# A change to a kernel

A Trainium2 kernel in raw Bass. Each change is traced through the code before it is run; then its result is given, and at the end why.

## The inputs

From the reference program:

~~~python
D_MODEL = 1024
BATCH = 1
SEQ = 512
DEPTH = 2
GRID_W = 64
CTX_LEN = 256
EPS = 1e-6
LN_EPS = 64e-5
MIX_W = D_MODEL
CHUNK = 128
A_GROUPS = 4
A_WIDTH = MIX_W // 2
A_GDIM = A_WIDTH // A_GROUPS
B_HEAD = 64
B_WIDTH = MIX_W // 2
B_HEADS = B_WIDTH // B_HEAD
DECAY_LORA = 64
AAA_LORA = 64
GATE_LORA = 128
C_WIDTH = MIX_W
C_HEADS = 4
C_HEAD = C_WIDTH // C_HEADS
QKV_BLOCK = 4
C_CHUNK = 128
D_FF = 2816
N_EVEN = (DEPTH + 1) // 2
N_ODD = DEPTH // 2
AB_IN = 2 * A_WIDTH + 3 * B_WIDTH + 2 * DECAY_LORA + 2 * AAA_LORA + GATE_LORA
C_IN = 2 * C_WIDTH + 4 * C_HEADS
_first_inputs = first_inputs
_narrow_inputs = first_inputs
DN_HEADS = 4
DN_DK = 128
DN_DV = 128
DN_QK = DN_HEADS * DN_DK
DN_V = DN_HEADS * DN_DV
DN_CONV = 5
CHUNK_2 = 64
N_DIR = 2
CF_WIDTH = 512
CF_CONV = 31
N_BRANCH = 2
D_IN = sum(SIZES)
_drawn_inputs = setup_inputs
def setup_inputs(seed=0):
    out = dict(first_inputs(seed))
    for name, value in second_inputs(seed + 1).items():
        if name != "x":
            out[name + "_2"] = value
    return out
def setup_inputs(seed=0):
    import zlib
    import numpy as np
    out = dict(_drawn_inputs(seed))
    spreads = {}
    factors = {'dn_norm_w_2': 3.445,
     'cf_conv_b_2': 8.0,
     'cf_ln_w_2': 5.789,
     'cf_ln_b_2': 8.0,
     'gate_b_2': 8.0}
    for name, (base, spread) in spreads.items():
        noise = np.random.default_rng([zlib.crc32(name.encode()), seed]).standard_normal(out[name].shape)
        drawn = base * np.exp(spread * noise) if base else spread * noise
        out[name] = __import__('jax').numpy.asarray(drawn.astype(out[name].dtype))
    for name, factor in factors.items():
        out[name] = (out[name] * factor).astype(out[name].dtype)
    return out
~~~

## The kernel

This version passes the check below. Parts that the changes do not touch are left out, as marked.

~~~python
from contextlib import ExitStack, contextmanager
import math
import concourse.bass as bass
from concourse import mybir
F32 = mybir.dt.float32
F32R = mybir.dt.float32r
U32 = mybir.dt.uint32
ALU = mybir.AluOpType
ACT = mybir.ActivationFunctionType
AX = mybir.AxisListType.X
P = 128
D = 1024
KD = D // P
CTX, LAT = 256, 512
T = CTX + LAT
DFF = 2816
KF = DFF // P
EPS = 1e-6
LN_EPS = 64e-5
RC = 64
# ... lines 21 to 23 left out
SLOTS = 4
ROWS, COLS = 8, 64
# ... lines 26 to 39 left out
    before = [s < t, s > t]
# ... lines 41 to 78 left out
class Signal:
    def __init__(self, sem):
        self.sem = sem
        self.seen = {}
    def due(self, who, n=1):
        self.seen[who.name] = k = self.seen.get(who.name, 0) + n
# ... lines 85 to 87 left out
    def skip(self, who, n):
        self.seen[who.name] = self.seen.get(who.name, 0) + n
class Engine:
    def __init__(self, name, e):
        self.name, self.e, self.turn, self.per = name, e, None, {}
        self.items = 0
        self.also = {}
        self.tiles = 0
    def wait_ge(self, sig, n=1):
        self.e.wait_ge(sig.sem, sig.due(self, n))
    @contextmanager
    def repeat(self, n, per):
        if n == 1:
            yield 0
            return
        with self.e.Fori(0, n) as i:
            before = {s: s.seen.get(self.name, 0) for s in SIGNALS}
            self.turn, self.per = i, per
            yield i
            self.turn = None
        for s in SIGNALS:
            got = s.seen.get(self.name, 0) - before[s]
            assert got == per.get(s, 0), (self.name, s.label, got, per.get(s, 0))
            s.seen[self.name] = before[s] + got * n
# ... lines 112 to 115 left out
def build(nc, A, out, ctx):
    SIGNALS.clear()
    V, S, G, M = nc.vector, nc.scalar, nc.gpsimd, nc.tensor
    def signal(name):
        q = Signal(ctx.enter_context(nc.semaphore(name)))
        q.label = name
        SIGNALS.append(q)
        return q
    def sb(name, n):
        return ctx.enter_context(nc.sbuf_tensor(name, [P, n], F32))
    def parts_at(name, n, before=0):
# ... lines 127 to 133 left out
    ring, ring_low = [], []
# ... lines 135 to 144 left out
    hlT = h_low[:, :].rearrange("p (k t) -> p k t", k=KD)
# ... lines 146 to 151 left out
    HH_FFN, WH_FFN = 21808, 28720
    hh_ffn = tiles8(parts_at("h_high_ffn", A8, HH_FFN))
    wh_ffn = [parts_at(f"w_high_ffn{i}", D, WH_FFN + D * i)[:, :] for i in range(SLOTS)]
# ... lines 155 to 161 left out
    banks = ctx.enter_context(nc.psum_tensor("bank", [P, 8 * 512], F32))
    psum = [banks[:, 512 * i:512 * i + 512] for i in range(8)]
    class Room:
        def __init__(self, at=0, end=ARENA, where=arena):
# ... lines 166 to 170 left out
    def cols(name, at=0, n=1):
        return vec[:, COL[name] + at:COL[name] + at + n]
    BOTH = [(0, CTX), (CTX, LAT)]
    LATENT = [(CTX, LAT)]
    def bank_of(pair, seg):
        return psum[2 * pair + (seg[0] == 0)][:, 0:seg[1]]
    landed = [signal(f"block_landed{i}") for i in range(SLOTS)]
    item_done = signal("block_used")
# ... lines 179 to 188 left out
    dve_step = signal("dve_step")
# ... lines 190 to 193 left out
    split_ready = signal("split_ready")
# ... lines 195 to 205 left out
    def link(e, step, ins):
        ins.then_inc(step.sem, 1)
        e.wait_ge(step)
    def loaded(e, n):
        e.e.wait_ge(extra_in.sem, 16 * n)
    def phase(e):
        if e.name != "sp":
            e.e.drain().then_inc(phase_done.sem, 1)
        e.wait_ge(phase_done, 4)
    def weights_sp(sp, w, n, start=0):
        def one(src, slot):
            sp.wait_ge(item_done)
            sp.e.dma_start(ring[slot][:, :], src).then_inc(landed[slot].sem, 16)
# ... lines 219 to 227 left out
    def split_pool(pool, n, high, start):
        pool.items = start
        for i in range(SLOTS):
            landed[i].seen["pool"] = 16 * ((start - i + SLOTS - 1) // SLOTS)
        def one(j):
            slot = (start + j) % SLOTS
            w, wh = ring[slot][:, :], high[slot]
            pool.wait_ge(landed[slot], 16)
            pool.e.sem_inc(block_seen.sem, 1)
            link(pool, pool_step, G.tensor_scalar(wh, w, 1.0, 0.0, ALU.mult, ALU.add))
            G.tensor_tensor(ring_low[slot][:, :], w, wh.bitcast(F32), ALU.subtract).then_inc(split_ready.sem, 1)
        turns = n // SLOTS
        with pool.repeat(turns, {pool_step: SLOTS, **{landed[i]: 16 for i in range(SLOTS)}}):
            for j in range(SLOTS):
                one(j)
        for j in range(turns * SLOTS, n):
            one(j)
    def split_product_pe(pe, n, high, xh, xl, segs):
        def one(tile, slot):
            pe.wait_ge(tile_read)
            pe.wait_ge(split_ready)
            landed[slot].skip(pe, 16)
            wl, wh = ring_low[slot], high[slot]
# ... lines 251 to 255 left out
            ins.then_inc(item_done.sem, 1)
# ... lines 257 to 265 left out
    def part(t, at=0):
        return lambda k, seg: t[:, k, seg[0] - at:seg[0] - at + seg[1]]
    block_starts = {}
    def product_pe(pe, n, rhs, segs, parts=(8,), loop=True, last_part=None):
        def one(tile, item):
            pe.wait_ge(tile_read)
            done = 0
            for b, nk in enumerate(parts):
                slot = (item + b) % SLOTS
                pe.wait_ge(landed[slot], 16)
# ... lines 276 to 282 left out
                ins.then_inc(item_done.sem, 1)
# ... lines 284 to 295 left out
    def tiles_act(act, n, evict, per=1, loop=True):
        def one(i, j):
            act.wait_ge(item_done, per)
# ... lines 299 to 323 left out
    def rms_dve(dve, segs, rt, scale, eps=EPS):
# ... lines 325 to 333 left out
        at = (i * KD + k) * 2 + (seg[0] == 0)
# ... lines 335 to 369 left out
    ADA_GROUPS, ADA_FIRST = 2 * 6 * D // 512, 2 * D // 512
    ada_rows = [arena[:, T + 512 * q:T + 512 * q + 512] for q in range(2)]
    cs = small[:, 0:16].rearrange("p (s k) -> p k s", s=2)
    def ada_pe(pe):
        def products(g, q):
            for k in range(KD):
                slot = (pe.items + k // 2) % SLOTS
                if k % 2 == 0:
                    pe.wait_ge(landed[slot], 16)
                ins = M.matmul(psum[2 + q][0:2, :], cs[:, k, :], ring[slot][:, (k % 2) * 512:(k % 2) * 512 + 512],
                               start=(k == 0), stop=(k == KD - 1))
                if k % 2:
                    ins.then_inc(item_done.sem, 1)
# ... lines 383 to 398 left out
        items, turns = pe.items, (ADA_GROUPS - 2 - ADA_FIRST) // 2
# ... lines 400 to 403 left out
        pe.items = items + 8 * turns
# ... lines 405 to 407 left out
    def ada_act(act, groups):
        with act.repeat(groups // 2, {item_done: 8}):
            for q in range(2):
                act.wait_ge(item_done, 4)
                S.activation(ada_rows[q][0:2, :], psum[2 + q][0:2, :], ACT.Identity).then_inc(made_act.sem, 1)
# ... lines 413 to 464 left out
        at = (0 if seg[0] == 0 else CTX + 1) + tap
        return raw[p][:, at:at + seg[1]]
    def mixer_ab_in_pe(pe):
        block_starts["ab"] = pe.items
        pe.wait_ge(split_ready, 4)
        for j in range(4):
            landed[(pe.items + j) % SLOTS].skip(pe, 16)
        for t in range(6):
            if t >= 2:
                pe.wait_ge(room_pe)
            for k in range(KD):
                slot = (pe.items + k // 2) % SLOTS
                at = slice((k % 2) * 512, (k % 2) * 512 + 512)
                wh, wl = wh_ab[slot][:, at], ring_low[slot][:, at]
                xh, xl = part(hh_ab)(k, (t * P, P)), part(hlT)(k, (t * P, P))
                for x, w, first, last in ((xh, wh, k == 0, False), (xh, wl, False, False), (xl, wh, False, k == KD - 1)):
                    ins = M.matmul(psum[4 + t % 2][:, :], x, w, start=first, stop=last)
                if t == 5 and k % 2:
                    ins.then_inc(item_done.sem, 1)
# ... lines 484 to 487 left out
    def mixer_ab_in_act(act):
        for t in range(6):
            if t < 5:
                act.wait_ge(prod_act)
            else:
                act.wait_ge(item_done, 4)
# ... lines 494 to 506 left out
        for i in range(12):
            act.wait_ge(item_done)
# ... lines 509 to 630 left out
    def lora_act(act):
        for pair in range(6):
            act.wait_ge(values_turned)
            slot, at = pair // 2, 512 * (pair % 2)
# ... lines 635 to 649 left out
    def lora_dve(dve):
# ... lines 651 to 666 left out
        for j in range(4):
# ... lines 668 to 671 left out
            V.scalar_tensor_tensor(t, t, cols("b_rk", j), rT[:, j, :], ALU.mult, ALU.mult).then_inc(bonus_made.sem, 1)
# ... lines 673 to 709 left out
    def four(bank, at=0):
# ... lines 711 to 720 left out
    def rwkv_pe(pe):
# ... lines 722 to 804 left out
        def outputs(i, d):
# ... lines 806 to 811 left out
            for j in range(4):
                y = psum[6][:, 256 + 64 * j:256 + 64 * j + 64]
                for lhs, rhs, first, last in ((GT[d][:, j, chunk_at(d, i)], ST[d][:, j, :], True, False),
                                              (SC1[i % 2][d][:, j, 1, :], VTOK[n][:, j, :], False, False),
                                              (SC0[i % 2][:, d, j, :], RS[:, d, j, :], False, True)):
                    for h in HALF:
                        M.matmul(y[h, :], lhs[h, :], rhs[h, :], start=first, stop=last)
            for j in range(4):
                st = psum[6][:, 64 * j:64 * j + 64]
                for lhs, rhs, first in ((kdT[d][:, j, chunk_at(d, i)], VTOK[n][:, j, :], True),
                                        (bT[d][:, j, chunk_at(d, i)], RS[:, d, j, :], False)):
                    for h in HALF:
                        ins = M.matmul(st[h, :], lhs[h, :], rhs[h, :], start=first, stop=not first)
# ... lines 825 to 863 left out
    def rwkv_act(act):
        def exps(i):
            for d in range(2):
# ... lines 867 to 869 left out
                S.activation(EM[d][:, :, 1 - d:65 - d], g, ACT.Exp, scale=-RDECAY)
                S.activation(PM[:, d], g, ACT.Exp, scale=RDECAY).then_inc(exps_ready.sem, 1)
        def keep_turned(i, s):
            act.wait_ge(turned)
            S.activation(XT[i % 2][:, 2 * s:2 * s + 2], psum[4][:, 256 * s:256 * s + 256]
                         .rearrange("p (j d t) -> p j d t", j=2, d=2), ACT.Identity).then_inc(xt_ready.sem, 1)
        def keep_half(s):
            act.wait_ge(p_done)
            S.activation(PS[:, s].rearrange("p d j t -> p d (j t)"), pair(s, 0, P), ACT.Identity)\
                .then_inc(p_ready.sem, 1)
        def keep_five(done, ready, d):
            act.wait_ge(done)
            S.activation(RS[:, d], four(psum[5], 256 * d), ACT.Identity).then_inc(ready.sem, 1)
        def keep_tokens(i, which):
            act.wait_ge(tok_done)
            for d in range(2):
                ins = S.activation((kdT, bT)[which][d][:, :, chunk_at(d, i)], four(TOKENS[which], 256 * d),
                                   ACT.Identity)
# ... lines 888 to 986 left out
    def rwkv_out_pe(pe):
        pe.wait_ge(made)
        for j in range(4):
            pe.wait_ge(tile_read)
            for n in range(NCH):
                bank, at = (psum[2 * (j % 2) + 1], n * RC) if n < 4 else (psum[2 * (j % 2)], (n - 4) * RC)
                for h in HALF:
                    ins = M.matmul(bank[h, at:at + RC], yacc[h, n, j, :], ident64[h], start=True, stop=True)
            ins.then_inc(prod_act.sem, 1)
    def rwkv_out_act(act):
        act.wait_ge(ms_ready)
        S.activation(ystat[:, 48:96], ystat[:, 48:96], ACT.Sqrt).then_inc(root_ready.sem, 1)
        for j in range(4):
            act.wait_ge(prod_act)
            for seg in BOTH:
                ins = S.activation(GT[1][:, j, seg[0]:seg[0] + seg[1]], bank_of(j % 2, seg), ACT.Identity,
                                   bias=cols("b_ln_b", j), scale=cols("b_ln_g", j))
            ins.then_inc(tile_read.sem, 1)
    def rwkv_out_dve(dve):
# ... lines 1006 to 1010 left out
        link(dve, dve_step, V.tensor_tensor(y, y, spread(0), ALU.subtract))
# ... lines 1012 to 1028 left out
    def keep(dst, segs, func=ACT.Identity):
# ... lines 1030 to 1046 left out
    hf = froom.take(KF * T).rearrange("p (k t) -> p k t", k=KF)
    grid = [froom.take((ROWS + 2) * (COLS + 2)).rearrange("p (r c) -> p r c", c=COLS + 2) for _ in range(2)]
    line = [froom.take(CTX + 2) for _ in range(2)]
    bside = [froom.take(T) for _ in range(2)]
    conv = [froom.take(T) for _ in range(2)]
    froom.at = HH_FFN
    fsq = froom.take(KD * T).rearrange("p (k t) -> p k t", k=KD)
    frt = froom.take(T)
    conv_ready, gelu_ready, pair_free = signal("conv_ready"), signal("gelu_ready"), signal("pair_free")
    assert froom.at <= WH_FFN
    def ffn_pe(pe, layer, segs):
        block_starts["ffn", layer] = pe.items
# ... lines 1059 to 1065 stand in the diff
        return grid[q][:, dy:dy + ROWS, dx:dx + COLS]
    def ffn_act(act, layer, segs):
        lo, hi = segs[0][0], segs[-1][0] + segs[-1][1]
        with act.repeat(KF // 2, {item_done: 4, conv_ready: 2, pair_free: 2}) as t:
            for q in range(2):
                act.wait_ge(item_done)
                act.wait_ge(pair_free)
                par = (act.tiles + 2 * q) % 2
                for seg in segs:
                    if seg[0]:
                        ins = S.activation(grid_at(q, 1, 1), bank_of(par, seg).rearrange("p (r c) -> p r c", c=COLS),
                                           ACT.Identity)
                    else:
                        ins = S.activation(line[q][:, 1:1 + CTX], bank_of(par, seg), ACT.Identity)
                ins.then_inc(tile_read.sem, 1)
                act.wait_ge(item_done)
                for seg in segs:
                    ins = S.activation(bside[q][:, seg[0]:seg[0] + seg[1]], bank_of(1 - par, seg), ACT.Identity)
                ins.then_inc(tile_read.sem, 1)
                act.wait_ge(conv_ready)
                S.activation(conv[q][:, lo:hi], conv[q][:, lo:hi], ACT.Gelu_apprx_tanh,
                             bias=vec[:, bass.ds(t * 2 + (COL["ffn_conv_b"] + KF * layer + q), 1)])\
                    .then_inc(gelu_ready.sem, 1)
        act.tiles += 2 * KF
        act.wait_ge(pair_free, 2)
    def ffn_dve(dve, layer, segs):
        for q in range(2):
            V.memset(grid[q], 0.0)
            link(dve, dve_step, V.memset(line[q], 0.0))
        dve.e.sem_inc(pair_free.sem, 2)
        lo, hi = segs[0][0], segs[-1][0] + segs[-1][1]
        taps = [(dy, dx) for dy in (1, 0, 2) for dx in (0, 1, 2)]
        with dve.repeat(KF // 2, {tile_read: 4, dve_step: 18, gelu_ready: 2}) as t:
            for q in range(2):
                w = lambda dy, dx: vec[:, bass.ds(t * 2 + (COL["ffn_conv"] + KF * (9 * layer + 3 * dy + dx) + q), 1)]
                dve.wait_ge(tile_read, 2)
                for n, (dy, dx) in enumerate(taps):
                    for seg in segs:
                        y = conv[q][:, seg[0]:seg[0] + seg[1]]
                        if seg[0]:
                            y, a = y.rearrange("p (r c) -> p r c", c=COLS), grid_at(q, dy, dx)
                        elif dy == 1:
                            a = line[q][:, dx:dx + CTX]
                        else:
                            continue
                        if n == 0:
                            ins = V.tensor_scalar(y, a, w(dy, dx), None, ALU.mult)
                        else:
                            ins = V.scalar_tensor_tensor(y, a, w(dy, dx), y, ALU.mult, ALU.add)
                    if n < 8:
                        link(dve, dve_step, ins)
                    else:
                        ins.then_inc(conv_ready.sem, 1)
                dve.wait_ge(gelu_ready)
# ... lines 1120 to 1125 stand in the diff
    tall = lambda r, w: r.take(KD * w).rearrange("p (k t) -> p k t", k=KD)
    xmT, xcT, zT, kqT = tall(mroom, T), tall(mroom, T), tall(mroom, LAT), tall(mroom, LAT)
    vtk = mroom.take(NC6 * D).rearrange("p (c f) -> p c f", c=NC6)
    hacc = mroom.take(NL * D).rearrange("p (c f) -> p c f", c=NL)
    ktk = h_all[:, :].rearrange("p (c f) -> p c f", c=NC6)
    mmask = mroom.take(5 * P)
    incl128 = [mmask[:, 0:P], mmask[:, P:2 * P]]
    neg128 = [mmask[:, 2 * P:3 * P], mmask[:, 3 * P:4 * P]]
    diag4 = mmask[:, 4 * P:5 * P]
    gcols = mroom.take(1)
# ... lines 1136 to 1156 left out
    def mlstm_in_pe(pe):
        block_starts["mlstm"] = pe.items
        for n, segs in ((8, BOTH), (8, LATENT), (1, BOTH)):
            split_product_pe(pe, n, wh_m, part(hh_m), part(hlT), segs)
    def mlstm_in_act(act):
        def evict(i, p):
            for seg in BOTH:
                ins = S.activation(xmT[:, i, seg[0]:seg[0] + seg[1]], bank_of(p, seg), ACT.Identity)
            return ins
        tiles_act(act, 8, evict, loop=False)
        for k in range(KD):
            act.wait_ge(to_act)
            S.activation(xcT[:, k, :], xcT[:, k, :], ACT.Silu, bias=cols("c_conv_b", k))
        tiles_act(act, 8, lambda i, p: S.activation(zT[:, i, :], bank_of(p, LATENT[0]), ACT.Sigmoid), loop=False)
        loaded(act, 9)
        def gates(i, p):
            for seg in BOTH:
                a, b = seg[0], seg[0] + seg[1]
                S.activation(RA[0:64, a:b], bank_of(p, seg)[0:64], ACT.Identity, bias=gcols[0:64, 0:1])
                ins = S.activation(RX[64:128, a:b], bank_of(p, seg)[64:128], ACT.Identity, bias=gcols[64:128, 0:1])
# ... lines 1177 to 1191 left out
    def mlstm_in_dve(dve):
        for k in range(KD):
            dve.wait_ge(tile_read)
            shift3_dve(dve, xmT[:, k, :], xcT[:, k, :], lambda tap: cols("c_conv", 8 * tap + k), BOTH, dve_step)\
                .then_inc(to_act.sem, 1)
        tile_read.skip(dve, 9)
    def mlstm_mid_pe(pe):
        for n in range(KD):
# ... lines 1200 to 1211 left out
            for m in range(2):
                ins = M.matmul(psum[2 * p + m][:, :], w[:, P * m:P * m + P], xcT[:, n, CTX:T], start=True, stop=True)
# ... lines 1214 to 1217 left out
        for c in range(NC6):
            for i, r in enumerate((RA, RW, RX, RK)):
# ... lines 1220 to 1227 left out
    def mlstm_mid_act(act):
        r = slice(0, 64)
        act.wait_ge(to_act)
        link(act, act_step, S.activation(RW[r, :], RX[r, :], ACT.Abs))
        S.activation(RW[r, :], RW[r, :], ACT.Exp, scale=-1.0).then_inc(to_dve.sem, 1)
        act.wait_ge(to_act)
        S.activation(RW[r, :], RW[r, :], ACT.Ln).then_inc(to_dve.sem, 1)
        for n in range(KD):
            for what, scale in (("v", 1.0), ("k", C_SCALE)):
                act.wait_ge(prod_act)
                p, dst = act.tiles % 2, vtk if what == "v" else ktk
                S.activation(dst[:, 0:2, P * n:P * n + P], psum[2 * p + 1][:, 0:256].rearrange("p (c f) -> p c f", c=2),
                             ACT.Identity, scale=scale)
                S.activation(dst[:, 2:6, P * n:P * n + P], psum[2 * p][:, :].rearrange("p (c f) -> p c f", c=4),
                             ACT.Identity, scale=scale).then_inc(tile_read.sem, 1)
# ... lines 1243 to 1245 left out
            S.activation(qstage(n), psum[2 * p][:, :], ACT.Identity)
            S.activation(kqT[:, n, :], psum[2 * p + 1][:, :], ACT.Identity, scale=C_SCALE).then_inc(tile_read.sem, 1)
            act.tiles += 1
        act.wait_ge(to_act)
        S.activation(RW[r, :], RW[r, :], ACT.Exp, scale=-1.0)
        S.activation(RX[r, :], RX[r, :], ACT.Exp, scale=-1.0)
        S.activation(mrow[r, 12:18], mrow[r, 12:18], ACT.Exp, scale=-1.0)
        S.activation(RK[r, :], RK[r, :], ACT.Exp).then_inc(made_act.sem, 1)
    C_SCALE = 1.0 / 16.0
    def qstage(n):
        return xmT[:, n, CTX:T]
    def mlstm_mid_dve(dve):
        r = slice(0, 64)
# ... lines 1259 to 1276 left out
        link(dve, dve_step, V.scalar_tensor_tensor(RB[r, :], RX[r, :], 0.0, RW[r, :], ALU.min, ALU.subtract))
        for c in range(NC6):
            for d, q in enumerate((slice(0, 32), slice(32, 64))):
# ... lines 1280 to 1285 left out
        link(dve, dve_step, V.tensor_tensor(RA[r, :], RA[r, :], RB[r, :], ALU.subtract))
        for i in range(NC6):
            for d, q in enumerate((slice(0, 32), slice(32, 64))):
# ... lines 1289 to 1307 left out
        link(dve, dve_step, V.tensor_tensor(chunks(RW), chunks(RK), per(0), ALU.subtract))
        link(dve, dve_step, V.tensor_tensor(RX[r, :], RB[r, :], RK[r, :], ALU.add))
        link(dve, dve_step, V.tensor_tensor(mrow[r, 12:18], mrow[r, 6:12], mrow[r, 0:6], ALU.subtract))
        link(dve, dve_step, V.tensor_copy(RM[r, :], RK[r, :]))
        V.tensor_tensor(chunks(RK), chunks(RA), per(6), ALU.subtract).then_inc(to_act.sem, 1)
# ... lines 1313 to 1319 left out
    def mlstm_scan_pe(pe):
        def first(u):
# ... lines 1322 to 1353 left out
        for u in range(len(UNITS) + 1):
            if u < len(UNITS):
                first(u)
# ... lines 1357 to 1360 left out
    def mlstm_scan_act(act):
        def first(u):
# ... lines 1363 to 1366 left out
            S.activation(kwb[u % 2], ktk[:, c, 256 * h:256 * h + 256], ACT.Identity, scale=ctk[:, c, 3, d, h:h + 1])\
                .then_inc(made_act.sem, 1)
            if c >= 2:
                act.wait_ge(to_act)
                S.activation(eb[u % 2], tb[u % 2], ACT.Exp, bias=ctk[:, c, 0, d, h:h + 1], scale=-1.0)\
                    .then_inc(to_dve.sem, 1)
        def second(u):
            i, d, h = UNITS[u]
            c = mchunk(d, i)
            if c >= 2:
                act.wait_ge(prod_read)
                S.activation(t1b[u % 2], psum[4 * (u % 2) + 1][:, 256:512], ACT.Identity,
                             scale=ctk[:, c, 1, d, h:h + 1]).then_inc(to_dve.sem, 1)
        for u in range(len(UNITS) + 1):
            if u < len(UNITS):
                first(u)
# ... lines 1383 to 1385 left out
    def mlstm_scan_dve(dve):
        seen = set()
        def first(u):
# ... lines 1389 to 1393 left out
            V.tensor_tensor(tb[u % 2], b[:, P:2 * P], neg128[d], ALU.subtract).then_inc(to_act.sem, 1)
            dve.wait_ge(to_dve)
            V.tensor_tensor(stb[u % 2], b[:, 0:P], eb[u % 2], ALU.mult).then_inc(made.sem, 1)
        def second(u):
# ... lines 1398 to 1401 left out
            if c >= 2:
                dve.e.sem_inc(prod_read.sem, 1)
# ... lines 1404 to 1414 left out
            if c >= 2:
# ... lines 1416 to 1418 left out
                if (c, h) in seen:
                    ins = V.scalar_tensor_tensor(dst, t1b[u % 2], den[:, 1:2], dst, ALU.mult, ALU.add)
                else:
                    seen.add((c, h))
                    ins = V.tensor_scalar(dst, t1b[u % 2], den[:, 1:2], None, ALU.mult)
            link(dve, unit_read, ins)
        for u in range(len(UNITS) + 1):
            if u < len(UNITS):
                first(u)
# ... lines 1428 to 1500 left out
    def delta_split_act(act, ready, high):
        for k in range(KD):
            if ready:
                act.wait_ge(to_act)
            S.activation(high[:, k, :], hT[:, k, CTX:T], ACT.Identity).then_inc(to_dve.sem, 1)
# ... lines 1506 to 1519 left out
    def delta_in_act(act, l):
        act.wait_ge(to_act)
        link(act, act_step, S.activation(gl, gx, ACT.Abs))
        link(act, act_step, S.activation(gl, gl, ACT.Exp, scale=-1.0))
        S.activation(gl, gl, ACT.Ln, bias=ones[:, 0:1]).then_inc(to_dve.sem, 1)
# ... lines 1525 to 1527 left out
        for i in range(13):
            if i < 12:
                act.wait_ge(item_done)
# ... lines 1531 to 1574 left out
    def delta_norm_dve(dve):
        for r in range(2):
# ... lines 1577 to 1579 left out
            scale = (float(P), P * EPS) if r == 0 else (1.0, EPS)
# ... lines 1581 to 1614 left out
    def delta_turn_dve(dve):
# ... lines 1616 to 1618 left out
        V.tensor_tensor(kdc, Gt, Gc, ALU.subtract).then_inc(to_act.sem, 1)
# ... lines 1620 to 1626 left out
    def delta_scan_pe(pe):
        B = [[psum[4 * d + i] for i in range(4)] for d in range(2)]
        for i in range(NL):
# ... lines 1630 to 1659 left out
            for d in range(2):
                pe.wait_ge(made)
                for h in range(4):
                    hs = slice(P * h, P * h + P)
# ... lines 1664 to 1666 left out
        delta_through.skip(pe, 2)
    def delta_scan_act(act):
        B = [[psum[4 * d + i] for i in range(4)] for d in range(2)]
        for i in range(NL):
            for d in range(2):
                act.wait_ge(prod_act)
                S.activation(QD[d], B[d][0][:, :].rearrange("p (h t) -> p h t", h=4), ACT.Exp)
                S.activation(DM[d], B[d][0][:, :].rearrange("p (h t) -> p h t", h=4), ACT.Identity)\
                    .then_inc(to_dve.sem, 1)
            for d in range(2):
                c = i if d == 0 else NL - 1 - i
                act.wait_ge(to_act)
                for h in range(4):
                    ins = S.activation(DM[d][:, h, :], DM[d][:, h, :], ACT.Exp, bias=gx[:, c, 4 * d + h:4 * d + h + 1])
                ins.then_inc(to_dve.sem, 1)
            for lv in range(1, 7):
                for d in range(2):
                    act.wait_ge(prod_act)
                    S.activation(PMd[d], B[d][0][:, :].rearrange("p (h t) -> p h t", h=4), ACT.Identity)\
                        .then_inc(made_act.sem, 1)
    def delta_scan_dve(dve):
# ... lines 1688 to 1691 left out
        for i in range(NL):
            for d in range(2):
                c = i if d == 0 else NL - 1 - i
                at = slice(P * c, P * c + P)
# ... lines 1696 to 1709 left out
            for lv in range(7):
                for d in range(2):
# ... lines 1712 to 1718 left out
                    if lv < 6:
                        link(dve, dve_step, V.tensor_tensor(XD[d], XD[d], B[d][1], ALU.subtract))
                        dve.e.sem_inc(made.sem, 1)
                    if lv <= 4:
                        for q in range(4):
                            at = slice(32 * q, 32 * q + 32)
                            ins = V.transpose(XTd[d][at, :, at], XD[d][at, :, at])
                        ins.then_inc(made.sem, 1)
                    else:
                        if lv < 6:
                            dve.wait_ge(prod)
                        V.tensor_tensor(XTd[d], XTd[d], B[d][2], ALU.subtract).then_inc(made.sem, 1)
# ... lines 1731 to 1737 left out
                    elif lv == 5:
                        V.tensor_tensor(RHd[d], vtok2[:, c], RHd[d], ALU.subtract)
# ... lines 1740 to 1754 left out
    def branch_pe(pe, l):
        block_starts["branch", l] = pe.items
        pe.wait_ge(made)
        split_product_pe(pe, 28, wh_d, part(hh_b, CTX), part(hlT), LATENT)
    def branch_act(act, l):
        delta_split_act(act, False, hh_b)
        for i in range(4):
            act.wait_ge(item_done)
            if i >= 2:
                act.wait_ge(val_used)
            S.activation(sgb[i % 2], bank_of(act.tiles % 2, LATENT[0]), ACT.Sigmoid).then_inc(tile_read.sem, 1)
            act.wait_ge(item_done)
            S.activation(vbb[i % 2], bank_of((act.tiles + 1) % 2, LATENT[0]), ACT.Identity).then_inc(tile_read.sem, 1)
            act.tiles += 2
        val_used.skip(act, 2)
        tiles_act(act, 4, lambda i, p: S.activation(zbT[:, i, :], bank_of(p, LATENT[0]), ACT.Silu), loop=False)
        tiles_act(act, 16, lambda i, p: S.activation(gatesT[:, i, :], bank_of(p, LATENT[0]), ACT.Sigmoid,
                                                     bias=cols("gate_b", 16 * l + i)), loop=False)
    def branch_dve(dve, l):
        delta_split_dve(dve, hh_b, lambda k: hlT[:, k, CTX:T]).then_inc(made.sem, 1)
# ... lines 1775 to 1777 left out
        for i in range(4):
# ... lines 1779 to 1782 left out
            w = lambda tap: cols("cf_conv", 4 * (31 * l + tap) + i)
            link(dve, dve_step, V.tensor_scalar(y, cpad[i][:, 0:LAT], w(0), cols("cf_conv_b", 4 * l + i),
# ... lines 1785 to 1787 left out
        tile_read.skip(dve, 20)
# ... lines 1789 to 1793 left out
    def join_pe(pe):
# ... lines 1795 to 1807 left out
        blocks_before.append(pe.items)
        for n in range(KD):
            slot = pe.items % SLOTS
            if n >= 2:
                pe.wait_ge(joined)
            pe.wait_ge(landed[slot], 16)
            for b, src in enumerate((zaT, ccT)):
                for k in range(4):
                    ins = M.matmul(psum[2 * (n % 2) + b][:, :], ring[slot][:, P * (4 * b + k):P * (4 * b + k) + P],
                                   src[:, k, :], start=(k == 0), stop=(k == 3))
            ins.then_inc(item_done.sem, 1)
            pe.items += 1
        joined.skip(pe, 2)
        pe.wait_ge(made)
        for n in range(KD):
            slot = pe.items % SLOTS
            if n >= 2:
                pe.wait_ge(joined)
            pe.wait_ge(landed[slot], 16)
            for k in range(KD):
                ins = M.matmul(psum[n % 2][:, :], ring[slot][:, P * k:P * k + P], ymixT[:, k, :],
                               start=(k == 0), stop=(k == KD - 1))
            ins.then_inc(item_done.sem, 1)
            pe.items += 1
        joined.skip(pe, 2)
    def join_act(act, l):
# ... lines 1834 to 1840 left out
        for j in range(4):
            S.activation(ccT[:, j, :], ccT[:, j, :], ACT.Silu, bias=cols("cf_ln_b", 4 * l + j),
                         scale=cols("cf_ln_w", 4 * l + j)).then_inc(to_dve.sem, 1)
        item_done.skip(act, 16)
    def join_dve(dve, l):
        item_done.seen[dve.name] = SLOTS + blocks_before[l]
# ... lines 1847 to 1850 left out
        ins = V.tensor_tensor(ccT, ccT, spread, ALU.subtract)
# ... lines 1852 to 1866 left out
        for h in range(4):
            dve.wait_ge(prod)
            V.scalar_tensor_tensor(zaT[:, h, :], psum[h][:, :], cols("dn_norm", l), zaT[:, h, :], ALU.mult, ALU.mult)
# ... lines 1870 to 1879 left out
        for n in range(KD):
            tile_ready(dve)
            link(dve, joined, V.tensor_tensor(xT[:, n, CTX:T], xT[:, n, CTX:T], psum[n % 2][:, :], ALU.add))
            dve.e.sem_inc(to_act.sem, 1)
    def tile_ready(dve):
        dve.wait_ge(item_done)
    def final_dve(dve):
        rms_dve(dve, LATENT, drt, 1.0 / D)
        for k in range(KD):
            V.scalar_tensor_tensor(hT[:, k, CTX:T], xT[:, k, CTX:T], cols("final_w", k), drt[:, CTX:T],
# ... lines 1890 to 1892 left out
    def _(e):
# ... lines 1894 to 1904 left out
        weights_sp(sp, A["ab_out"], SLOTS)
        e.dma_start(xT, A["x_in"]).then_inc(moved.sem, 16)
        phase(sp)
        weights_sp(sp, A["ab_out"], 8, start=SLOTS)
        weights_sp(sp, A["ffn_up0"], 2 * KF)
        weights_sp(sp, A["ffn_down0"], 24)
        weights_sp(sp, A["c_in"], SLOTS)
# ... lines 1912 to 1914 left out
        weights_sp(sp, A["c_in"], 17, start=SLOTS)
        weights_sp(sp, A["c_out"], 8)
        weights_sp(sp, A["ffn_up1"], 2 * KF)
        weights_sp(sp, A["ffn_down1"], 24)
        for l in range(2):
            weights_sp(sp, A[f"d_in{l}"], SLOTS)
# ... lines 1921 to 1923 left out
            weights_sp(sp, A[f"d_in{l}"], 16, start=SLOTS)
# ... lines 1925 to 1929 left out
        e.dma_start(out, hT[:, :, CTX:T]).then_inc(stored.sem, 16)
        sp.wait_ge(stored, 16)
    @block.tensor
    def _(e):
        pe = Engine("pe", e)
        e.sem_inc(item_done.sem, SLOTS)
# ... lines 1936 to 1954 left out
        ffn_pe(pe, 0, BOTH)
# ... lines 1956 to 1958 left out
        phase(pe)
        mlstm_in_pe(pe)
        phase(pe)
        mlstm_mid_pe(pe)
        phase(pe)
        mlstm_scan_pe(pe)
        phase(pe)
        mlstm_out_pe(pe)
        phase(pe)
        product_pe(pe, 8, lambda k, seg: zT[:, k, :], LATENT)
# ... lines 1969 to 1975 stand in the diff
        for l in range(2):
            rms_pe(pe, lambda k: hT[:, k, :], KD, LATENT)
            phase(pe)
            delta_in_pe(pe, l)
            phase(pe)
            delta_norm_pe(pe)
            phase(pe)
            delta_turn_pe(pe)
            phase(pe)
            delta_scan_pe(pe)
# ... lines 1986 to 1989 left out
        rms_pe(pe, lambda k: hT[:, k, :], KD, LATENT)
        phase(pe)
    @block.scalar
    def _(e):
        act = Engine("act", e)
        e.sem_inc(tile_read.sem, 2)
        item_done.skip(act, SLOTS)
        act.wait_ge(inputs_in, 48)
        S.activation(small[:, 0:16], cols("c", 0, 16), ACT.Silu).then_inc(made_act.sem, 1)
# ... lines 1999 to 2019 left out
        ffn_act(act, 0, BOTH)
# ... lines 2021 to 2025 left out
        mlstm_in_act(act)
        phase(act)
        mlstm_mid_act(act)
        phase(act)
        mlstm_scan_act(act)
        phase(act)
        mlstm_out_act(act)
        phase(act)
        tiles_act(act, 8, keep_squared(lambda k: xmT[:, k, :], lambda k: ysq1[:, k, :], LATENT), loop=False)
        root_act(act, LATENT, mrt)
# ... lines 2036 to 2042 stand in the diff
        phase(act)
        for l in range(2):
            rms_act(act, lambda k: xT[:, k, :], lambda k: hT[:, k, :], KD, LATENT, drt, added=l > 0)
            delta_split_act(act, True, hh_d)
            phase(act)
            delta_in_act(act, l)
            phase(act)
            delta_norm_act(act)
            phase(act)
            delta_turn_act(act)
# ... lines 2053 to 2058 left out
        rms_act(act, lambda k: xT[:, k, :], lambda k: hT[:, k, :], KD, LATENT, drt, added=True)
        phase(act)
    @block.vector
    def _(e):
        dve = Engine("dve", e)
        tile_read.skip(dve, 2)
# ... lines 2065 to 2082 left out
        tile_read.skip(dve, 8)
# ... lines 2084 to 2086 left out
        split_dve(dve, BOTH, hh_ffn, to_dve)
        phase(dve)
        ffn_dve(dve, 0, BOTH)
        V.drain().then_inc(made.sem, 1)
        tile_read.skip(dve, 8)
# ... lines 2092 to 2096 left out
        mlstm_in_dve(dve)
        phase(dve)
        mlstm_mid_dve(dve)
        phase(dve)
        mlstm_scan_dve(dve)
        phase(dve)
        mlstm_out_dve(dve)
        phase(dve)
        tile_read.skip(dve, 8)
        residual_dve(dve, LATENT, lambda k: xmT[:, k, :], mrt, 2)
# ... lines 2107 to 2113 stand in the diff
        phase(dve)
        for l in range(2):
            prenorm_dve(dve, LATENT, drt, cols("norm_w", 8 * l, 8))
            delta_split_dve(dve, hh_d, lambda k: hl_d[:, k, :])
            phase(dve)
            delta_in_dve(dve, l)
            phase(dve)
            delta_norm_dve(dve)
            phase(dve)
            delta_turn_dve(dve)
# ... lines 2124 to 2132 left out
    def _(e):
        pool = Engine("pool", e)
        def phases(n):
            for _ in range(n):
                phase(pool)
        phases(1)
        split_pool(pool, 23, wh_ab, block_starts["ab"])
        phases(3)
        rwkv_pool(pool)
        phases(3)
        split_pool(pool, 2 * KF, wh_ffn, block_starts["ffn", 0])
# ... lines 2144 to 2150 stand in the diff
            split_pool(pool, 16, wh_d, block_starts["delta", l])
            phases(4)
            split_pool(pool, 28, wh_d, block_starts["branch", l])
            phases(1)
        phases(1)
def tiles_of(w, n=P):
    import numpy as np
    k, m = w.shape
    return np.ascontiguousarray(w.reshape(k // P, P, m // n, n).transpose(2, 1, 0, 3)).reshape(m // n, P, -1)
def lay_out(I):
    import numpy as np
    r = lambda a: np.asarray(a).reshape(-1, P)
    rows = {"c": np.concatenate([r(I["c"]), r(I["c_ctx"])]), "ada_b": r(I["ada_b"]), "mix_pre": r(I["norm_mix_pre"]),
            "mix_post": r(I["norm_mix_post"]), "ffn_pre": r(I["norm_ffn_pre"]), "ffn_post": r(I["norm_ffn_post"]),
            "ffn_conv": r(I["ffn_conv"]), "ffn_conv_b": r(I["ffn_conv_b"]), "norm_w": r(I["norm_w_2"]),
# ... lines 2166 to 2205 left out
    for l in range(2):
        L[f"ada_w{l}"] = np.ascontiguousarray(I["ada_w"][l].reshape(4, 2, P, 12, 512).transpose(3, 0, 2, 1, 4))\
            .reshape(48, P, 2 * 512)
        up = I["ffn_up"][l].reshape(D, 2, KF, P).transpose(0, 2, 1, 3).reshape(D, 2 * DFF)
# ... lines 2210 to 2217 left out
def kernel(**inputs):
# ... lines 2219 to 2223 left out
    for name, a in lay_out({n: np.asarray(v) for n, v in inputs.items()}).items():
# ... lines 2225 to 2232 left out
~~~

## The check

Each version is built for the chip and then run in the instruction-level simulator with its race detector on. The run must end, and the outputs must be finite and agree with the reference within bounds. A version can fail by a data race, a semaphore race, a deadlock, NaN or inf, wrong values, a read of memory that it has not written, or a refusal by the build. The simulator fills memory that was never written with NaN and refuses most reads of bytes that still belong to an earlier tile. The race detector takes semaphore waits and drains, with what follows from them, as order. Queue order serves between TensorE's matmuls and transposes, except in the row-tile case below; on another engine it does not order a compute instruction's write after an earlier compute instruction's read, whatever the distance. It also counts as data races, when nothing orders them, two engines on one PSUM bank and 32-partition quadrant, reads included; two matmuls from different row tiles of one tiling mode into one bank and quadrant; and two Pool instructions in which different Q7 cores both read or both write the same 16 partitions, the cores being counted from each operand's start partition. A wait on an engine's compute instruction covers its earlier compute instructions. Most reads of SBUF or PSUM bytes last written under another tensor's name are refused, padding included.

## Change 1, to the kernel above

~~~diff
--- before.py
+++ after.py
@@ -1059,7 +1059,8 @@
         split_product_pe(pe, 2 * KF, wh_ffn, part(hh_ffn), part(hlT), segs)
     def ffn_down_pe(pe, layer, segs):
         rhs = lambda k, seg: hf[:, k, seg[0]:seg[0] + seg[1]]
-        pe.e.wait_ge(pair_free.sem, layer * (KF + 2) + 2 + 16)
+        if not layer:
+            pe.e.wait_ge(pair_free.sem, 2 + 16)
         product_pe(pe, 1, rhs, segs, parts=(8, 8, 6), last_part=made)
         product_pe(pe, KD - 1, rhs, segs, parts=(8, 8, 6))
     def grid_at(q, dy, dx):
@@ -1120,6 +1121,88 @@
                 k = hf[:, bass.ds(t * 2 + q, 1), lo:hi].rearrange("p a t -> p (a t)")
                 link(dve, dve_step, V.tensor_tensor(k, conv[q][:, lo:hi], bside[q][:, lo:hi], ALU.mult))
                 dve.e.sem_inc(pair_free.sem, 1)
+    a_read = signal("conv_side_read")
+    taps_done, gelu_done, pair_done = signal("taps_done"), signal("gelu_done"), signal("pair_done")
+    grid_clear, w_high_ready = signal("grid_clear"), signal("weights_high_ready")
+    grid_room = lambda q: conv[q][:, CTX:T].rearrange("p (r c) -> p r c", c=COLS)
+    A_BANK, B_BANK = (psum[6], psum[7]), (psum[4], psum[5])
+    def latent_up_pe(pe):
+        def product(bank, slot):
+            pe.wait_ge(split_ready)
+            landed[slot].skip(pe, 16)
+            wl, wh = ring_low[slot], wh_ffn[slot]
+            for k in range(KD):
+                at = slice(k * P, k * P + P)
+                xh, xl = hh_ffn[:, k, CTX:T], hlT[:, k, CTX:T]
+                M.matmul(bank, wh[:, at], xh, start=k == 0, stop=False)
+                M.matmul(bank, wh[:, at], xl, start=False, stop=False)
+                ins = M.matmul(bank, wl[:, at], xh, start=False, stop=k == KD - 1)
+            ins.then_inc(item_done.sem, 1)
+        with pe.repeat(KF // 2, {split_ready: 4, a_read: 2, pair_done: 2, **{landed[i]: 16 for i in range(SLOTS)}}):
+            for q in range(2):
+                pe.wait_ge(a_read)
+                product(A_BANK[q], (pe.items + 2 * q) % SLOTS)
+                pe.wait_ge(pair_done)
+                product(B_BANK[q], (pe.items + 2 * q + 1) % SLOTS)
+        pe.items += 2 * KF
+    def split_high_act(act, item):
+        slot = item % SLOTS
+        act.wait_ge(landed[slot], 16)
+        S.activation(wh_ffn[slot], ring[slot][:, :], ACT.Identity).then_inc(w_high_ready.sem, 1)
+    def split_low_dve(dve, item):
+        slot = item % SLOTS
+        dve.wait_ge(w_high_ready)
+        V.tensor_tensor(ring_low[slot][:, :], ring[slot][:, :], wh_ffn[slot].bitcast(F32), ALU.subtract)\
+            .then_inc(split_ready.sem, 1)
+    def latent_up_act(act, first):
+        for i in range(SLOTS):
+            landed[i].seen["act"] = 16 * ((first - i + SLOTS - 1) // SLOTS)
+        for i in range(2):
+            split_high_act(act, first + i)
+        act.wait_ge(grid_clear)
+        for t in range(KF):
+            q = t % 2
+            if 2 * t + 2 < 2 * KF:
+                split_high_act(act, first + 2 * t + 2)
+            act.wait_ge(item_done, 2 if t else 1)
+            act.wait_ge(pair_done)
+            a = A_BANK[q].rearrange("p (r c) -> p r c", c=COLS)
+            S.activation(grid_at(q, 1, 1), a, ACT.Identity)
+            S.activation(grid_room(q), a, ACT.Identity, scale=cols("ffn_conv", KF * 13 + t)).then_inc(a_read.sem, 1)
+            if 2 * t + 3 < 2 * KF:
+                split_high_act(act, first + 2 * t + 3)
+            act.wait_ge(taps_done)
+            S.activation(conv[q][:, CTX:T], conv[q][:, CTX:T], ACT.Gelu_apprx_tanh,
+                         bias=cols("ffn_conv_b", KF + t)).then_inc(gelu_done.sem, 1)
+        item_done.skip(act, 1)
+    def latent_up_dve(dve, first):
+        for q in range(2):
+            ins = V.memset(grid[q], 0.0)
+        ins.then_inc(grid_clear.sem, 1)
+        a_read.skip(dve, 2)
+        item_done.seen["dve"] = SLOTS + first
+        def gate(t):
+            dve.wait_ge(gelu_done)
+            dve.wait_ge(item_done, 2)
+            V.tensor_tensor(hf[:, t, CTX:T], conv[t % 2][:, CTX:T], B_BANK[t % 2], ALU.mult).then_inc(pair_done.sem, 1)
+        for i in range(2):
+            split_low_dve(dve, first + i)
+        for t in range(KF):
+            if t:
+                split_low_dve(dve, first + 2 * t + 1)
+                gate(t - 1)
+            if 2 * t + 2 < 2 * KF:
+                split_low_dve(dve, first + 2 * t + 2)
+            dve.wait_ge(a_read)
+            taps = [(dy, dx) for dy in range(3) for dx in range(3) if (dy, dx) != (1, 1)]
+            for n, (dy, dx) in enumerate(taps):
+                y = grid_room(t % 2)
+                ins = V.scalar_tensor_tensor(y, grid_at(t % 2, dy, dx), cols("ffn_conv", KF * (9 + 3 * dy + dx) + t), y,
+                                             ALU.mult, ALU.add)
+                if n < 7:
+                    link(dve, dve_step, ins)
+            ins.then_inc(taps_done.sem, 1)
+        gate(KF - 1)
     NC6 = T // MC
     NL = LAT // MC
     mroom = Room()
@@ -1969,7 +2052,10 @@
         rms_pe(pe, lambda k: ysq1[:, k, :], KD, LATENT)
         rms_pe(pe, lambda k: hT[:, k, :], KD, LATENT)
         phase(pe)
-        ffn_pe(pe, 1, LATENT)
+        e.sem_inc(a_read.sem, 2)
+        e.sem_inc(pair_done.sem, 2)
+        block_starts["ffn", 1] = pe.items
+        latent_up_pe(pe)
         ffn_down_pe(pe, 1, LATENT)
         rms_pe(pe, lambda k: fsq[:, k, :], KD, LATENT)
         phase(pe)
@@ -2036,7 +2122,7 @@
         rms_act(act, lambda k: xT[:, k, :], lambda k: hT[:, k, :], KD, LATENT, frt, added=True)
         prenorm_act(act, LATENT, 3)
         phase(act)
-        ffn_act(act, 1, LATENT)
+        latent_up_act(act, block_starts["ffn", 1])
         tiles_act(act, KD, keep_squared(lambda k: hT[:, k, :], lambda k: fsq[:, k, :], LATENT), per=3, loop=False)
         root_act(act, LATENT, frt)
         to_act.skip(act, KD)
@@ -2107,7 +2193,7 @@
         prenorm_dve(dve, LATENT, frt)
         split_dve(dve, LATENT, hh_ffn, to_dve)
         phase(dve)
-        ffn_dve(dve, 1, LATENT)
+        latent_up_dve(dve, block_starts["ffn", 1])
         V.drain().then_inc(made.sem, 1)
         tile_read.skip(dve, 8)
         residual_dve(dve, LATENT, lambda k: hT[:, k, :], frt, 5)
@@ -2144,7 +2230,6 @@
         phases(1)
         split_pool(pool, 17, wh_m, block_starts["mlstm"])
         phases(5)
-        split_pool(pool, 2 * KF, wh_ffn, block_starts["ffn", 1])
         phases(1)
         for l in range(2):
             phases(1)
~~~

### Trace

1. The hunks, in order.
 - `ffn_down_pe`: the `pair_free` wait is now taken for layer 0 only.
 - New block: six signals (`a_read`, `taps_done`, `gelu_done`, `pair_done`, `grid_clear`, `w_high_ready`), banks 4 to 7, and `latent_up_pe/act/dve` using `wh_ffn`, `ring`, `ring_low`, `grid`, `conv[..CTX:T]`, `hf`.
 - PE: two `sem_inc` of 2, `block_starts["ffn", 1]` and `latent_up_pe` replace `ffn_pe`.
 - ACT and DVE: `latent_up_act` and `latent_up_dve` replace `ffn_act` and `ffn_dve`.
 - Pool: the 44-block split of layer 1 is removed.

2. Weight items. ACT makes high parts 0, 1, then per t items 2t+2 and 2t+3, ending with 42 and 43 at t = 20. DVE makes low parts 0, 1, 2 (t=0), then 2t+1 and 2t+2, ending with 43 at t = 21. Both run 0..43 in order, so `w_high_ready` reaching j+1 means item j. PE takes `split_ready` once per item: a_t is item 2t, b_t is 2t+1. The counts are 44 on all three.

3. Can ACT overwrite `wh_ffn[slot]` while PE still reads item j-4? `act.wait_ge(landed[slot], 16)` starts from 16*((first-i+3)//4), the number of earlier items in slot i. SP issues that load only after `sp.wait_ge(item_done)`; with the SLOTS credit, this means item j-4's product is finished. DVE's `ring_low` write follows `w_high_ready`, so it inherits this. In the other direction, SP's reload of `ring[slot]` follows `item_done`, which follows `split_ready`, DVE's read, and ACT's read. Both directions close, including the next `landed` increment against ACT's wait.

4. PSUM. PE's a_t waits `a_read >= t+1`, with 2 from PE itself, so for t = 2 it needs ACT's first increment. That increment is on the second read of bank 6, and a wait on it covers the earlier read. b_t waits `pair_done >= t+1`; at t = 2 gate(0), the only reader of bank 4, is done. ACT reads a_t after `item_done`: 1, then 2 each time, giving 1, 3, ..., 43, which is item 2t complete. DVE's gate(t) waits SLOTS+first+2t+2, which is b_t complete. Each accumulation group starts at k=0 and owns its bank; the Trainium skill's PSUM page requires that first-matmul flag and limits an output to one bank, and 512 fp32 fits exactly.

5. The conv and grid buffers at t = 2 (q = 0). ACT waits `pair_done >= 3`, so gate(0) has read `conv[0]`. ACT's own wait on `taps_done` at t=0 means the taps have finished with `grid[0]`. DVE's first tap waits `a_read >= 5` at t=2 (2 skipped, plus 3), the third ACT increment. Taps on one `y` are separated by `link`; the eighth raises `taps_done`, then Gelu runs in place, then `gelu_done` releases the gate. ACT's next write follows that gate. The VectorE page warns that its drain does not protect a read-after-write, but here every dependence carries a semaphore. The two memsets reach the border reads through `grid_clear`, ACT and `a_read`; its increment is on the second memset and covers the first.

6. Deadlock at a middle trip, t = 10. ACT needs item 22 landed (item 18, a_9, done and already waited), then item 20. PE's a_10 needs low part 20, made by DVE at t=9 before its taps; b_9 needs low part 19, from the start of DVE's t=9, whose high part came in ACT's t=8. ACT's `pair_done >= 11` needs gate(8), which is in DVE's t=9 before its taps. ACT's item 23 needs b_9, which PE did before a_10. DVE's t=10 needs high parts 21 and 22, both already made, and gate(9), whose Gelu ended ACT's t=9. First trip: DVE splits 0, 1 and 2, all produced before ACT waits on a_0. Last trip: no item 44 is asked for, and gate(21) follows Gelu 21. No cycle.

7. Do the starting increments race? PE raises both semaphores by 2 before its first product. Every ACT increment of `a_read` and every DVE increment of `pair_done` follows an `item_done` from that product, so the credit always comes first. ACT's `pair_done` wait likewise sits behind an `item_done` wait.

8. Loop bookkeeping. Per turn `latent_up_pe` takes `split_ready` 4, `a_read` 2, `pair_done` 2, and skips 16 on each of four slots; this equals `per`. Advancing items by 4 keeps slots fixed over 11 turns. `tile_read` loses 44 increments on ACT, 44 waits on PE and 44 on DVE; the tile parity change of 44 is even on either side. ACT's `item_done` total is 1+42+1 = 44.

9. Was the removed `pair_free` wait needed? PE ends its loop having seen `pair_done >= 22`, hence gates 0..19. The down product's first two parts read k = 0..15. Part three, k = 16..21, takes `last_part=made`, raised by `V.drain()` after gate(21). The layer 0 call keeps its 18. ACT's write of `fsq` over `hh_ffn` waits three down items, which lie behind all up products on PE. The final `pair_free` wait on ACT has no remaining use in layer 1.

10. Values and legality. `KF*13+t` is the centre tap of layer 1 (9+3+1), the others are `KF*(9+3*dy+dx)+t`, and the bias is `KF+t`. The product has the same three terms. The high part is written by `ACT.Identity`, as `delta_split_act` already does for a high part. Gate has one PSUM input; the taps have none; no Pool instruction touches PSUM. `hf` and both `conv` halves are written by the current engines before each read.

11. Pool's removed `block_seen` increments: 44 fewer. No printed line waits on that semaphore; the deciding lines, if any, are left out. Pool's `phases(5)` and `phases(1)` remain, and its later `split_pool` sets the `landed` counts absolutely. `block_starts` is filled in the tensor block, before scalar and vector, as `join_dve` also relies on with `blocks_before`.

12. Weighing: no fault is found on the printed lines. The riskiest access is ACT's write of `wh_ffn[slot]` against PE's reads, closed by `act.wait_ge(landed[slot], 16)` behind SP's `item_done` wait. The residual doubt is an unseen waiter on `block_seen`. The forecast is that it passes.

Verdict before the run: it passes the check (chance of passing: 80 in 100).

### Result

The version passed the check. It also gave the right result on a Trainium2 chip.

## Why change 1 passed

A near version deadlocked:

~~~text
DeadlockException: Deadlock detected!
simulate(): machine quiescent with 29 timeline(s) still parked — deadlock:
  core 0 I-14839: parked on SemWait { wait: SyncWait { sync_type: semaphore, id: 104, ant_name: Some("block_used"), wait_mode: sem_ge_imm, wait_value: Some(271), wait_reg: None }, receive_overhead_ns: 8 }
  core 0 I-18735: parked on SemWait { wait: SyncWait { sync_type: semaphore, id: 110, ant_name: Some("sums_ready"), wait_mode: sem_ge_imm, wait_value: Some(12), wait_reg: None }, receive_overhead_ns: 7 }
[cut]
~~~

From that version to this one (the hunks that bear on the fault; 6 others are left out):

~~~diff
--- before.py
+++ after.py
@@ -1060,7 +1060,5 @@
     def ffn_down_pe(pe, layer, segs):
         rhs = lambda k, seg: hf[:, k, seg[0]:seg[0] + seg[1]]
-        if layer:
-            pe.wait_ge(pair_done, 14)
-        else:
+        if not layer:
             pe.e.wait_ge(pair_free.sem, 2 + 16)
         product_pe(pe, 1, rhs, segs, parts=(8, 8, 6), last_part=made)
~~~

The place where this version could most easily have broken is the hand-over from the up product to the down product.

In the near version, layer 1 reaches `pe.wait_ge(pair_done, 14)` in `ffn_down_pe`. `wait_ge` goes through `due`, which adds to the count already seen. `latent_up_pe` has taken 2 waits per turn over 11 turns, so PE stands at 22 and asks for 36. The only increments are `e.sem_inc(pair_done.sem, 2)` and one per `gate`, 22 of them: 24 in all. The wait can never be met, so PE stops before the down product.

The message shows waits on `block_used` (271) and `sums_ready` (12). The visible part does not name PE's wait. These are likely engines starved by PE, which raises `block_used`. That rule, a count above every possible increment, comes from the code.

The passing version has only `if not layer:` there. It needs no further wait: PE's last `pair_done` wait, 22, already covers gates 0 to 19, more than k = 0..15 of the first two parts. Step k = 16..21 relies on `last_part=made`, raised by `V.drain()` after `gate(KF - 1)`; the body that uses it is left out.

The six other hunks between the two versions are not printed, and no run isolates them.

The trace in hindsight. The forecast was right. Step 9 decided it: PE's loop ends with `pair_done >= 22`, which is 2 credits and gates 0 to 19, so dropping the layer 1 wait is safe. Recounted, the 44 items, the ACT waits 1, 3, ..., 43 plus the skip of 1, and the 24 increments of `pair_done` agree with the code. 

Step 9's `last_part` and step 11's `block_seen` rest partly on left-out lines. The result settles the doubt over a waiter on `block_seen` for this check. The trace ranked the `wh_ffn` rewrite as riskiest; the near version broke instead at a `pair_done` wait that stood where step 9 examined the removed `pair_free` wait.

To carry over. When a wait is swapped to a new semaphore through a helper that adds to the count already seen, add its argument to the earlier waits and compare the sum with every increment that can occur. Before dropping it, check which writes the last earlier wait covers.
